# A change to a kernel

A Trainium2 kernel in Tile. Each change is traced through the code before it is run; then its result is given, and at the end why.

## The inputs

From the reference program:

~~~python
D_MODEL = 1024
BATCH = 1
SEQ = 1024
DEPTH = 1
CHUNK = 64
HEAD_DIM = 64
M_HEADS = 4
R_HEADS = 6
W_HEADS = 6
M_WIDTH = M_HEADS * HEAD_DIM
R_WIDTH = R_HEADS * HEAD_DIM
W_WIDTH = W_HEADS * HEAD_DIM
MIX_WIDTH = M_WIDTH + R_WIDTH + W_WIDTH
CONV_WIDTH = 4
W_LORA = 64
A_LORA = 64
G_LORA = 128
D_FF = -(-8 * D_MODEL // (3 * 256)) * 256
M_COLS = 4 * M_WIDTH + 2 * M_HEADS
R_COLS = 4 * R_WIDTH
W_COLS = 3 * W_WIDTH + W_LORA + A_LORA + G_LORA
P_COLS = M_COLS + R_COLS + W_COLS
RMS_EPS = 1e-6
HEAD_LN_EPS = 1e-5
RWKV_LN_EPS = 64e-5
ROPE_BASE = 10000.0
M_INIT = -1e30
kernel_name = "hybrid_mlstm_retention_rwkv7_trunk"
_first_inputs = setup_inputs
_narrow_inputs = setup_inputs
~~~

The reference program's inputs, by name, type and shape:

~~~text
x: float32 [1, 1024, 1024]
w_in: float32 [1, 1024, 3976]
ln1_g: float32 [1, 1024]
ln2_g: float32 [1, 1024]
lnf_g: float32 [1024]
m_conv: float32 [1, 4, 512]
m_b_i: float32 [1, 4]
m_b_f: float32 [1, 4]
m_ln_g: float32 [1, 256]
rw_mu: float32 [1, 1408]
rw_w0: float32 [1, 384]
rw_w_up: float32 [1, 64, 384]
rw_a0: float32 [1, 384]
rw_a_up: float32 [1, 64, 384]
rw_g_up: float32 [1, 128, 384]
rw_k_k: float32 [1, 384]
rw_k_a: float32 [1, 384]
rw_r_k: float32 [1, 384]
rw_ln_g: float32 [1, 384]
rw_ln_b: float32 [1, 384]
w_out: float32 [1, 1024, 1024]
w_gate: float32 [1, 1024, 2816]
w_up: float32 [1, 1024, 2816]
w_down: float32 [1, 2816, 1024]
~~~

## The kernel

This version passes the check below. Parts that the changes do not touch are left out, as marked.

~~~python
import math
from contextlib import ExitStack, nullcontext
from itertools import chain
import numpy as np
import concourse.bass as bass
import concourse.tile as tile
from concourse import mybir
from concourse._compat import with_exitstack
F32 = mybir.dt.float32
F32R = mybir.dt.float32r
AF = mybir.ActivationFunctionType
ALU = mybir.AluOpType
AX = mybir.AxisListType
PSUM = bass.MemoryType.PSUM
DRAM = bass.MemoryType.DRAM
P = 128
T = 1024
D = 1024
HF = 512
KT = 8
DH = 64
NC64 = 16
D_FF = 2816
FT = D_FF // P
EDEC = math.exp(-0.5)
M_INIT = -1e30
RMS_EPS = 1e-6
VEC = {}
# ... lines 29 to 35 left out
NVEC = _n
CST = {}
# ... lines 38 to 44 left out
NCST = _n
@with_exitstack
def trunk_kernel(ctx: ExitStack, tc: tile.TileContext, a: dict, out: bass.AP):
    nc = tc.nc
    V, S, G, PE, SY = nc.vector, nc.scalar, nc.gpsimd, nc.tensor, nc.sync
    const = ctx.enter_context(tc.tile_pool(name="const", bufs=1))
    act = ctx.enter_context(tc.tile_pool(name="act", bufs=4))
    dram = ctx.enter_context(tc.tile_pool(name="dram", bufs=1, space=DRAM))
    WRAW, WHL = 3, 4
    wp = ctx.enter_context(tc.tile_pool(name="wp", bufs=1))
    ev = ctx.enter_context(tc.tile_pool(name="ev", bufs=4))
    ps_a = ctx.enter_context(tc.tile_pool(name="ps_a", bufs=3, space=PSUM))
    ps_m = ctx.enter_context(tc.tile_pool(name="ps_m", bufs=3, space=PSUM))
    ps_c = ctx.enter_context(tc.tile_pool(name="ps_c", bufs=2, space=PSUM))
    def acc_tile():
        return ps_a.tile([P, HF], F32, name="acc", tag="acc")
    def misc_tile():
        return ps_m.tile([P, HF], F32, name="misc", tag="misc")
    def chain_tile():
        return ps_c.tile([P, HF], F32, name="chain", tag="chain")
    vec = const.tile([P, NVEC], F32, name="vec")
    SY.dma_start(out=vec, in_=a["vec"])
    def vc(name, i=0):
        lo = VEC[name][0] + i
        return vec[:, lo:lo + 1]
    def cc(name):
        lo, hi = CST[name]
        return cst[:, lo:hi]
    def split_hi(hi, src, scale=1.0):
        S.activation(hi, src, AF.Copy, scale=scale)
    def split_lo(lo, src, hi, eng=None):
        (eng or V).tensor_tensor(lo, src, hi.bitcast(F32), ALU.subtract)
    def w_tile(k, n, name, dtype, bufs):
        return wp.tile([P, 528], dtype, name=name, tag=name, bufs=bufs)[:, 0:k * n].rearrange("p (k c) -> p k c", k=k)
    def w_part(src):
        raw = w_tile(*src.shape[1:], "wraw", F32, WRAW)
        SY.dma_start(out=raw, in_=src)
        return raw
    def w_split(raw, eng=None):
        hi, lo = (w_tile(*raw.shape[1:], n, F32R, WHL) for n in ("whi", "wlo"))
        split_hi(hi, raw)
        split_lo(lo, raw, hi, eng)
        return [(hi[:, j, :], lo[:, j, :]) for j in range(hi.shape[1])]
    def split_parts(parts, eng=None):
        return [w for p in parts for w in w_split(p, eng)]
    def load_w(src, eng=None):
        return split_parts([w_part(src[:, k:k + 4]) for k in (0, 4)], eng)
    def three(ps, w, xh, xl, ks=range(KT)):
        for k in ks:
            hi, lo = w[k]
            PE.matmul(ps, lhsT=hi, rhs=xh[:, k, :], start=(k == 0), stop=False)
            PE.matmul(ps, lhsT=hi, rhs=xl[:, k, :], start=False, stop=False)
            dense[0] = PE.matmul(ps, lhsT=lo, rhs=xh[:, k, :], start=False, stop=(k == KT - 1)).ins
    clock, events = [10.0], {}
    def late(eng):
        return tc.issue_after(next(i for i in reversed(nc.cur_bb.bb.instructions) if i.engine == eng.engine))
    dense = [None]
    def signal(name, after=0.0):
        events[name] = clock[0] + after
    def weave(gens, sharing):
        live = [[0.0, None, g] for g in gens + sharing]
        holder = None
        while live:
            ready = [math.inf if (holder and s is not holder and s[2] in sharing) else
                     max(s[0], events.get(s[1], math.inf)) if s[1] else s[0] for s in live]
            clock[0] = max(clock[0], min(ready))
            s = next(s for s, r in zip(live, ready) if r <= clock[0])
            with nullcontext() if s[2] in sharing or dense[0] is None else tc.issue_after(dense[0]):
                got = next(s[2], None)
            if s is holder:
                holder = None
            if got is None:
                live.remove(s)
            elif isinstance(got, str):
                s[0], s[1] = clock[0], got
            else:
                clock[0] += got[0]
                s[0], s[1] = clock[0] + got[1], None
                if len(got) == 3:
                    holder = s
    QUARTERS = (range(0, 2), range(2, 4), range(4, 6), range(6, 8))
    PART, TOK = 6 * 0.23, 12 * 0.47e-3
    def rms_stats(pool, acc, ntt, tag, dst):
        ps = misc_tile()
        for t in range(ntt):
            for j, s in enumerate(acc):
                PE.matmul(ps[:, t:t + 1], lhsT=s[:, t * P:(t + 1) * P], rhs=ones1, start=(j == 0), stop=(j == len(acc) - 1))
        ms = pool.tile([P, KT], F32, name="ms", tag=f"ms{tag}")
        V.tensor_scalar(ms[:, :ntt], ps[:, :ntt], 1.0 / D, RMS_EPS, ALU.mult, ALU.add)
        G.tensor_tensor(dst[:, :ntt], ms[:, :ntt], neghalf[:, :ntt], ALU.pow)
    def rms_expand(ps, rstd, t0, n):
        for t in range(n):
            PE.matmul(ps[:, t * P:(t + 1) * P], lhsT=rstd[:, t0 + t:t0 + t + 1].broadcast_to([P, P]),
                      rhs=ident, start=True, stop=True)
    two = (0, 1)
    ym_dram = [dram.tile([HF, 256], F32, name=f"ym_dram{h}", tag=f"ym_dram{h}") for h in two]
    yw_dram = [dram.tile([2, P, HF], F32, name=f"yw_dram{h}", tag=f"yw_dram{h}") for h in two]
    gate_dram = [dram.tile([6, P, HF], F32, name=f"gate_dram{h}", tag=f"gate_dram{h}") for h in two]
    add_dram = [dram.tile([3, P, HF], F32, name=f"add_dram{h}", tag=f"add_dram{h}") for h in two]
    mqk_dram = [dram.tile([4, P, HF], F32, name=f"mqk_dram{h}", tag=f"mqk_dram{h}") for h in two]
    v_dram = [dram.tile([HF, 2048], F32, name=f"v_dram{h}", tag=f"v_dram{h}") for h in two]
    GT = const.tile([P, 2, KT, 4], F32, name="GT")
    rstd = const.tile([P, KT], F32, name="rstd_x")
    rdec = const.tile([P, KT, 6], F32, name="rdec")
    rhalf = const.tile([P, KT], F32, name="rhalf")
    RS = const.tile([P, T], F32, name="RS")
    def rows_of(q):
        return slice(q * 64, (q + 1) * 64)
    big = ctx.enter_context(tc.tile_pool(name="big", bufs=2))
    ph1 = ctx.enter_context(ExitStack())
    sb = ph1.enter_context(tc.tile_pool(name="sb", bufs=1, reuse_waits="tile"))
    at = ph1.enter_context(tc.tile_pool(name="at", bufs=1, reuse_waits="tile"))
    NT = 9
    LAT, CHAIN, INV, ATT, NORM, MIX = (1.2, 1.6), 3.4, 28.0, 4.0, 4.0, 1.6
    def tmp(shape=None, name="t"):
        t = sb.tile([P, 520], F32, name=name, tag="t", bufs=NT)
        if shape is None:
            return t[:, 0:HF]
        n = int(np.prod(shape[1:]))
        v = t[:shape[0], 0:n]
        if len(shape) == 3:
            v = v.rearrange("p (a b) -> p a b", b=shape[2])
        return v
    def etmp(n=HF, name="e"):
        return ev.tile([P, 516], F32, name=name, tag="ev")[:, 0:n]
    xh, xl = zip(*([act.tile([P, KT, HF], F32R, name="act", tag="act") for _ in two] for _ in two))
    raw = [big.tile([P, KT, HF], F32, name="x_raw", tag="E") for _ in two]
    cst = const.tile([P, NCST], F32, name="cst")
    def load_x(h, k, n=2):
        SY.dma_start(out=raw[h][:, k:k + n], in_=a["xT"][:, k:k + n, h * HF:(h + 1) * HF])
    def w_cm(idx):
        return [w_part(a["w_cm"][idx][:, k:k + 4]) for k in (0, 4)]
# ... lines 177 to 184 left out
    first += [w_cm(2), [sb.tile([P, KT, P], F32, name="first_w", tag="kb")]]
# ... lines 186 to 189 left out
    neghalf = const.tile([P, 16], F32, name="neghalf")
    G.memset(neghalf, -0.5)
    ones1 = const.tile([P, 1], F32, name="ones1")
    S.activation(ones1, neghalf[:, 0:1], AF.Copy, scale=-2.0)
    omu = const.tile([P, 11], F32, name="omu")
    V.tensor_scalar(omu, vec[:, VEC["mu"][0]:VEC["mu"][1]], -1.0, 1.0, ALU.mult, ALU.add)
    hka = const.tile([P, 3], F32, name="hka")
    V.tensor_scalar(hka, vec[:, VEC["k_a"][0]:VEC["k_a"][1]], 0.5, None, ALU.mult)
    oka = const.tile([P, 3], F32, name="oka")
    V.tensor_scalar(oka, vec[:, VEC["k_a"][0]:VEC["k_a"][1]], -0.5, 1.0, ALU.mult, ALU.add)
    hw0 = const.tile([P, 3], F32, name="hw0")
    V.tensor_scalar(hw0, vec[:, VEC["w0"][0]:VEC["w0"][1]], 0.5, None, ALU.mult)
    ha0 = const.tile([P, 3], F32, name="ha0")
    V.tensor_scalar(ha0, vec[:, VEC["a0"][0]:VEC["a0"][1]], 0.5, None, ALU.mult)
    up = sb.tile([P, 384], F32, name="up", tag="up")
    SY.dma_start(out=up, in_=a["wa_up"])
    sums = [[tmp(name="sqa") for _ in two] for _ in two]
    def split_x(h, k):
        xt, hi = raw[h][:, k, :], xh[h][:, k, :]
        S.activation(hi, xt, AF.Copy, scale=vc("ln1_g", k))
        V.scalar_tensor_tensor(xl[h][:, k, :], in0=xt, scalar=vc("ln1_g", k), in1=hi.bitcast(F32),
                               op0=ALU.mult, op1=ALU.subtract)
    def square_x(h, k):
        xt, acc = raw[h][:, k, :], sums[h][k % 2]
        sq = tmp(name="sq") if k > 1 else acc
        S.activation(sq, xt, AF.Square)
        if k > 1:
            (V if k % 2 else G).tensor_tensor(acc, acc, sq, ALU.add)
    def x_steps():
        for k in range(KT):
            if k < 4:
                square_x(0, 2 * k)
                square_x(0, 2 * k + 1)
            split_x(1, k)
            if k > 3:
                square_x(1, k - 4)
            yield
        for k in range(4, KT):
            square_x(1, k)
            yield
    def scale_x():
        h = len(scaled)
        scaled.append(h)
        rms_stats(sb, sums[h], 4, "a", rstd[:, 4 * h:4 * h + 4])
        ps = misc_tile()
        rms_expand(ps, rstd, 4 * h, 4)
        S.copy(out=RS[:, h * HF:(h + 1) * HF], in_=ps)
        if h:
            G.tensor_scalar(rhalf, rstd, 0.5, None, ALU.mult)
            G.tensor_tensor(rdec, rstd.unsqueeze(2).broadcast_to([P, KT, 6]),
                            cc("kdec").unsqueeze(1).broadcast_to([P, KT, 6]), ALU.mult)
# ... lines 241 to 248 left out
    w_hi, w_lo = (sb.tile([P, KT, P], F32R, name="first_hl", tag="X", bufs=2) for _ in two)
# ... lines 250 to 252 left out
    def proj(*tiles, ws=None, between=iter(())):
        ws = ws or [load_w(a["w_cm"][idx], V) for idx, _ in tiles]
        for h in range(2):
            for (idx, done), w in zip(tiles, ws):
                ps = acc_tile()
                for ks in QUARTERS:
                    three(ps, w, xh[h], xl[h], ks)
                    next(between, None)
                    if ks.stop < KT:
                        yield PART, 0.0, True
                done(h, ps)
                yield (PART, 0.0, True) if h == 0 or w is not ws[-1] else (PART, 0.0)
    def evict(ps, h, dst):
        if h == len(scaled):
            scale_x()
        V.tensor_tensor(dst, ps, RS[:, h * HF:(h + 1) * HF], ALU.mult)
    carries = sb.tile([P, 11], F32, name="carry", tag="carry")
    def shift_mix(idx, alloc_p, alloc_m, done):
        carry = carries[:, idx:idx + 1]
        def mix(h, ps):
# ... lines 273 to 280 left out
            m = alloc_m()
            S.activation(m, p[:, 1:HF + 1], AF.Copy, scale=omu[:, idx:idx + 1])
            V.scalar_tensor_tensor(m, in0=p[:, 0:HF], scalar=vc("mu", idx), in1=m, op0=ALU.mult, op1=ALU.add)
            done(h, m)
        return idx, mix
    wa = []
    def take_wa(h, m):
        S.activation(m[0:64, :], m[0:64, :], AF.Tanh)
        wa.append(m)
    rkv = {}
    def rwkv_proj():
        rp = lambda: tmp((P, HF + 1), "rp")
        tiles = [shift_mix(0, rp, lambda: sb.tile([P, HF], F32, name="wa", tag="wa", bufs=2), take_wa)]
        for i in range(3):
            if i:
                yield f"taken{i - 1}"
            for n, j in (("r", 2), ("k", 5), ("v", 8)):
                def take(h, m, n=n, i=i):
                    rkv[n, i, h] = m
                    if n == "v":
                        signal(f"rkv{i}{h}", 1.5)
                tiles.append(shift_mix(j + i, rp, tmp, take))
            if i == 0:
                yield from proj(*tiles[:3], ws=first, between=x_steps())
# ... lines 305 to 307 left out
            tiles = []
    c3 = lambda z: z.rearrange("p (c t) -> p c t", t=64)
    hv, hv_E = {}, {}
    def rwkv_prep():
        for i in range(3):
            for h in range(2):
                yield f"rkv{i}{h}"
                if i:
                    yield f"chain{i - 1}{h}"
                yield from rwkv_half(i, h, *(rkv[n, i, h] for n in "rkv"))
    def rwkv_half(i, h, r, k, v):
        ch = slice(i * P, (i + 1) * P)
        pa = misc_tile()
        PE.matmul(pa, lhsT=up[64:128, ch], rhs=wa[h][64:128, :], start=True, stop=True)
        pw = misc_tile()
        PE.matmul(pw, lhsT=up[0:64, ch], rhs=wa[h][0:64, :], start=True, stop=True)
        th = tmp(name="th")
        S.activation(th, pa, AF.Tanh, scale=0.5, bias=ha0[:, i:i + 1])
        kk = tmp(name="kk")
        S.activation(kk, k, AF.Copy, scale=vc("k_k", i))
        t1 = tmp(name="t1")
        S.activation(t1, kk, AF.Square)
        pn = misc_tile()
        for t in range(4):
            PE.matmul(pn[:, 2 * t:2 * t + 2], lhsT=t1[:, t * P:(t + 1) * P], rhs=cc("ind"), start=True, stop=True)
        rn = sb.tile([P, 8], F32, name="rn", tag="rn")
        V.tensor_scalar(rn, pn[:, 0:8], 1e-24, None, ALU.max)
        G.tensor_tensor(rn, rn, neghalf[:, 0:8], ALU.pow)
        yield 2.6, 4.0
        S.activation(t1, th, AF.Identity, scale=hka[:, i:i + 1], bias=oka[:, i:i + 1])
        V.tensor_tensor(k, k, t1, ALU.mult)
        V.scalar_tensor_tensor(t1, in0=r, scalar=vc("r_k", i), in1=k, op0=ALU.mult, op1=ALU.mult)
        pb = misc_tile()
        PE.matmul(pb, lhsT=cc("bones"), rhs=t1, start=True, stop=True)
        V.tensor_tensor(t1, pb, v, ALU.mult)
        S.activation(t1, t1, AF.Identity, bias=vc("ln_b", i))
        SY.dma_start(out=add_dram[h][i], in_=t1)
        X = sb.tile([P, 8, 2, 64], F32, name="X", tag="X", bufs=2)
        pt = misc_tile()
        for t in range(4):
            PE.matmul(pt[:, t * P:(t + 1) * P], lhsT=v[:, t * P:(t + 1) * P], rhs=cc("center"), start=True, stop=True)
        p4 = pt.rearrange("p (t q d) -> p t q d", t=4, q=2)
        S.copy(out=X[64:128, 1::2, 0, :], in_=p4[64:128, :, 0, :])
        S.copy(out=X[0:64, 0::2, 1, :], in_=p4[0:64, :, 1, :])
        S.copy(out=X[64:128, 0::2, 0, :], in_=p4[0:64, :, 0, :])
        S.copy(out=X[0:64, 1::2, 1, :], in_=p4[64:128, :, 1, :])
        cs = tmp(name="cs")
        S.activation(cs, pw, AF.Tanh, scale=0.5, bias=hw0[:, i:i + 1])
        V.tensor_scalar(cs, cs, 0.5, 0.5, ALU.mult, ALU.add)
        for z in (slice(z, z + P) for z in range(0, HF, P)):
            V.tensor_tensor_scan(cs[:, z], data0=cc("reset"), data1=cs[:, z], initial=0.0, op0=ALU.mult, op1=ALU.add)
        er = tmp((P, 8, 65), "er")
        G.memset(er[:, :, 0:1], 1.0)
        S.activation(er[:, :, 1:65], c3(cs), AF.Exp, scale=-EDEC)
        ek = cs
        S.activation(ek, cs, AF.Exp, scale=EDEC)
        if h:
            signal(f"taken{i}", 3.0)
        yield 2.0, 6.0
        pe = misc_tile()
        for t in range(4):
            for q in range(2):
                PE.matmul(pe[rows_of(q), t * P:(t + 1) * P],
                          lhsT=rn[:, 2 * t + q:2 * t + q + 1].broadcast_to([P, 64]), rhs=ident,
                          start=True, stop=True)
# ... lines 373 to 375 left out
        E = big.tile([P, 8, 2, 256], F32, name="E", tag="E")
        kb = sb.tile([P, 8, 2, 64], F32, name="kb", tag="kb")
        for q in range(2):
            rows = rows_of(q)
            V.tensor_tensor(kb[rows, :, q, :], c3(th)[rows], c3(ek)[rows], ALU.mult)
            V.tensor_tensor(kb[rows, :, 1 - q, :], c3(k)[rows], c3(ek)[rows], ALU.mult)
            V.tensor_tensor(E[rows, :, q, 128:192], c3(kk)[rows], er[rows, :, 0:64], ALU.mult)
            G.tensor_tensor(E[rows, :, q, 192:256], c3(r)[rows], er[rows, :, 1:65], ALU.mult)
        yield 1.2, 7.0
        for c0 in range(0, 8, 4):
            grams = [misc_tile().rearrange("p (c x) -> p c x", c=4) for _ in two]
            for c in range(4):
                for q, g4 in enumerate(grams):
                    rows = rows_of(q)
                    PE.matmul(g4[:, c, :], lhsT=kb[rows, c0 + c, :, :].rearrange("p a t -> p (a t)"),
                              rhs=E[rows, c0 + c, q, 128:256], start=True, stop=True)
            for q, g4 in enumerate(grams):
                rows, orow = rows_of(q), rows_of(1 - q)
                cs4 = slice(c0, c0 + 4)
                msk = cc("mask_k").unsqueeze(1).broadcast_to([P, 4, 64])
                V.tensor_tensor(E[orow, cs4, q, 192:256], g4[rows, :, 0:64], msk[rows], ALU.mult)
                V.tensor_tensor(E[orow, cs4, q, 128:192], g4[orow, :, 0:64], msk[orow], ALU.mult)
                V.tensor_tensor(E[:, cs4, q, 64:128], g4[:, :, 64:128],
                                cc("mask_r").unsqueeze(1).broadcast_to([P, 4, 64]), ALU.mult)
        dl = sb.tile([P, 8], F32, name="dl", tag="dl", bufs=3)
# ... lines 401 to 404 left out
        yield 2.2, 4.0
        V.tensor_tensor(kb, kb, er[:, :, 64:65].unsqueeze(3).broadcast_to([P, 8, 2, 64]), ALU.mult)
        for c0 in range(0, 8, 4):
            pt = misc_tile()
            for c in range(4):
                PE.transpose(out=pt[:, c * P:(c + 1) * P], in_=kb[:, c0 + c, :, :].rearrange("p a t -> p (a t)"),
                             identity=ident)
            S.copy(out=E[:, c0:c0 + 4, :, 0:64], in_=pt.rearrange("p (c q d) -> p c q d", c=4, q=2))
        hv[i, h] = dict(E=E, X=X, dl=dl)
        signal(f"prep{i}{h}", 1.0)
        yield 1.0, 1.0
    blk = lambda q, b: slice((1 - q) * 64 + b * 32, (1 - q) * 64 + b * 32 + 32)
    col = lambda b: slice(192 + b * 32, 224 + b * 32)
    lane = lambda g: slice(32 * g, 32 * g + 32)
    def rwkv_inverse_issue(i, h, E):
        ab_d = dram.tile([2, 2, 8, 32, 32], F32, name="ab_d", tag=f"ab_d{i}{h}")
        for q in range(2):
            for b in range(2):
                SY.dma_start(out=ab_d[b, q].rearrange("c s t -> s c t"), in_=E[blk(q, b), :, q, col(b)])
        return ab_d
    def rwkv_inverse():
        for i in range(3):
            for h in range(2):
                yield f"ab{i}{h}"
                E, ab_d = hv_E[i, h]
                MN = sb.tile([P, 32, 32], F32, name="MN", tag="MN")
                R = sb.tile([P, 8, 32], F32, name="R", tag="R")
# ... lines 432 to 435 left out
                tv = ev.tile([P, 516], F32, name="rt", tag="ev")[:, 0:480].rearrange("p (s t) -> p s t", t=32)
                with late(V):
                    V.tensor_tensor(tv, mf[:, 34:34 + 15 * 66:66].unsqueeze(2).broadcast_to([P, 15, 32]), MN[:, 2:31:2], ALU.mult)
                V.tensor_tensor(MN[:, 1:30:2], MN[:, 1:30:2], tv, ALU.add)
                for u in range(1, 31, 2):
                    n, w = (u + 4) // 4, 31 - u
                    tv = sb.tile([P, 256], F32, name="rt", tag="tq", bufs=2)[:, 0:2 * n * w].rearrange("p (s j t) -> p s j t", j=2, t=w)
# ... lines 443 to 447 left out
                r_d = dram.tile([2, 2, 8, 32, 32], F32, name="r_d", tag=f"r_d{i}{h}")
# ... lines 449 to 452 left out
                T11, Q = (sb.tile([P, 8, 32], F32, name="tq", tag="tq", bufs=2) for _ in two)
                for q in range(2):
                    for b in range(2):
                        SY.dma_start(out=E[blk(q, b), :, q, col(b)], in_=r_d[b, q].rearrange("c s t -> s c t"))
                yield 0.0, 9.0
                for q in range(2):
                    with late(V):
                        V.transpose(out=T11[blk(q, 0)], in_=E[blk(q, 0), :, q, col(0)])
                pqr = misc_tile()
                q3, r3 = (pqr[:, z:z + 256].rearrange("p (c t) -> p c t", c=8) for z in (0, 256))
                for c in range(8):
                    for q in range(2):
                        PE.matmul(q3[blk(q, 1), c, :], lhsT=E[blk(q, 0), c, q, col(1)], rhs=T11[blk(q, 0), c, :],
                                  start=True, stop=True)
                for q in range(2):
# ... lines 468 to 476 left out
    def rwkv_chain():
        for i in range(3):
            yield from rwkv_chain_pair(i)
    def rwkv_chain_pair(i):
        st = None
        for h in range(2):
# ... lines 483 to 485 left out
            for c in range(8):
                if c == 7 and h == 0:
                    yield f"prep{i}1"
                if c % 4 == 0:
                    if len(yws) > 1:
                        yield f"out{len(yws) - 2}"
                    yw = sb.tile([P, 4, 64], F32, name="yw", tag="yw", bufs=2)
                    var = sb.tile([P, 4], F32, name="yvar", tag="yvar", bufs=2)
                first, last = h == 0 and c == 0, h == 1 and c == 7
                if first:
                    st = sb.tile([P, 64], F32, name="st", tag="st", bufs=2)
                    G.memset(st, 0.0)
                    for q in range(2):
                        G.memset(X[rows_of(q), 0, q, :], 0.0)
                chn = chain_tile()
                pm = sb.tile([P, 64], F32, name="pm", tag="pm", bufs=2)
                for q in range(2):
                    PE.matmul(chn[rows_of(1 - q), 0:64], lhsT=E[:, c, q, 128:192], rhs=X[:, c, q, :],
                              start=True, stop=True, skip_group_check=True)
                S.copy(out=pm, in_=chn[:, 0:64])
                yield 0.4, LAT[0]
                for q in range(2):
                    PE.matmul(chn[rows_of(q), 64:128], lhsT=E[rows_of(1 - q), c, q, 192:256], rhs=pm[rows_of(1 - q), :],
                              start=False, stop=True, skip_group_check=True)
                for q in range(2):
                    d, o = rows_of(q), rows_of(1 - q)
                    PE.matmul(chn[o, 192:256], lhsT=E[d, c, q, 192:256], rhs=st[d, :], start=False, stop=False,
                              skip_group_check=True)
# ... lines 514 to 516 left out
                for q in range(2):
                    if not last:
                        PE.matmul(chn[rows_of(q), 128:192], lhsT=E[:, c, q, 0:64], rhs=X[:, c, q, :], start=False, stop=True,
                                  skip_group_check=True)
                for q in range(2):
                    PE.matmul(chn[rows_of(1 - q), 192:256], lhsT=E[:, c, q, 64:128], rhs=X[:, c, q, :], start=False, stop=True,
                              skip_group_check=True)
                if not last:
                    nX, n = (X, c + 1) if c < 7 else (hv[i, 1]["X"], 0)
                    nst = sb.tile([P, 64], F32, name="st", tag="st", bufs=2)
                    for q in range(2):
                        d = rows_of(q)
                        V.scalar_tensor_tensor(nX[d, n, q, :], in0=st[d, :], scalar=dl[d, c:c + 1],
                                               in1=chn[d, 128:192], op0=ALU.mult, op1=ALU.add)
                        G.tensor_copy(nst[d, :], nX[d, n, q, :])
                S.copy(out=yw[:, c % 4, :], in_=chn[:, 192:256])
                S.activation(sb.tile([P, 64], F32, name="ysq", tag="ysq"), chn[:, 192:256], AF.Square,
# ... lines 534 to 543 left out
    def rwkv_out():
        yield "gate"
        for i in range(3):
            for h in range(2):
                yield f"prep{i}{h}"
                for b in range(2):
                    n = 4 * i + 2 * h + b
                    sl = slice(b * 256, b * 256 + 256)
                    gate = lambda: sb.tile([P, 256], F32, name="gate", tag="gate", bufs=2)
# ... lines 553 to 578 left out
    def rwkv_gate():
        gup = a_tile("gup")
        SY.dma_start(out=gup, in_=a["g_up"])
        def take(h, s):
            S.activation(s, s, AF.Tanh, scale=0.5)
            V.tensor_scalar(s, s, 0.5, 0.5, ALU.mult, ALU.add)
            for i in range(3):
                pg = misc_tile()
                PE.matmul(pg, lhsT=gup[:, i * P:(i + 1) * P], rhs=s, start=True, stop=True)
                for w in range(2):
                    g = etmp(name="g")
                    S.activation(g, pg, AF.Copy, scale=1.0 if w else vc("ln_g", i))
                    SY.dma_start(out=gate_dram[h][3 * w + i], in_=g)
# ... lines 592 to 594 left out
    def mlstm_proj(j):
        carry = sb.tile([P, 3], F32, name="carry3", tag="carry3", bufs=2)
# ... lines 597 to 616 left out
    def tok_proj(g, ts=range(KT)):
# ... lines 618 to 622 left out
        for part in [w_part(a[f"w_tm{g}"][:, k:k + 2]) for k in range(0, KT, 2)]:
            if nv:
                heads = part[:, :, 0:64 * nv].rearrange("p k (h d) -> p k h d", d=64)
                mean = sb.tile([P, 2, nv], F32, name="wmean", tag="wmean", bufs=2)
# ... lines 627 to 630 left out
        for t in ts:
# ... lines 632 to 634 left out
            if g in (2, 3, 4):
                rot = at.tile([P, P], F32, name="rot", tag="rot", bufs=2)
# ... lines 637 to 673 left out
    def a_tile(name, n=384, parts=P):
        return at.tile([P, 384], F32, name=name, tag="a", bufs=11)[0:parts, 0:n]
    def mlstm_gates():
# ... lines 677 to 686 left out
        S.activation(t0, t0, AF.Ln, bias=1.0)
# ... lines 688 to 691 left out
        bl_d = dram.tile([2, 32], F32, name="bl_d", tag="bl_d")
        SY.dma_start(out=bl_d[0].unsqueeze(1), in_=t1[:, P - 1:P])
        SY.dma_start(out=bl_d[1].unsqueeze(1), in_=gf[:, P - 1:P])
        m2 = at.tile([4, 2, 8], F32, name="m2", tag="m2")
        for w in range(2):
            SY.dma_start(out=m2[:, w], in_=bl_d[w].rearrange("(c h) -> h c", h=4))
        mp = at.tile([4, 9], F32, name="mp4", tag="mp4")
# ... lines 699 to 701 left out
        mp_d = dram.tile([32], F32, name="mp_d", tag="mp_d")
        SY.dma_start(out=mp_d.rearrange("(c h) -> h c", h=4), in_=mp[:, 0:8])
        mpl = at.tile([32, 1], F32, name="mpl", tag="mpl")
# ... lines 705 to 707 left out
        ng = at.tile([32, 1], F32, name="ngl", tag="ngl")
        V.tensor_scalar(ng, t1[:, P - 1:P], -1.0, None, ALU.mult)
        g_d = dram.tile([32, P], F32, name="g_d", tag="g_d")
        SY.dma_start(out=g_d, in_=t1)
        V.tensor_tensor(gf, gf, t1, ALU.add)
        S.activation(gf, gf, AF.Exp, scale=-1.0)
        S.activation(gi, t1, AF.Exp, scale=-1.0, bias=mpl)
        S.activation(t0, gg, AF.Exp, bias=ng)
        V.tensor_scalar(t0, t0, 0.125, None, ALU.mult)
        dec = at.tile([32, 1], F32, name="dec", tag="dec")
        S.activation(dec, mpl, AF.Exp, bias=ng)
        d_d = dram.tile([32], F32, name="d_d", tag="d_d")
        SY.dma_start(out=d_d.unsqueeze(1), in_=dec)
        decr = at.tile([P, 8, 2], F32, name="decr", tag="decr")
        dfull = at.tile([P, 32], F32, name="dfull", tag="dfull")
# ... lines 723 to 726 left out
        tok = at.tile([P, 4, 8, 4], F32, name="gtok", tag="gtok")
# ... lines 728 to 730 left out
        S.copy(out=tok, in_=pt[:, 0:P].rearrange("p (w c h) -> p w c h", w=4, c=8))
        mg.update(g_d=g_d, decr=decr, gs=tok[:, 0], emr=tok[:, 1], iw=tok[:, 2], sw=tok[:, 3])
    CS, RR = {}, {}
    def head_norm(y, n, eps, sq, gate):
        S.activation(sq, y, AF.Square)
        var = sb.tile([P, 8], F32, name="var", tag="var", bufs=2)[:, 0:n]
        V.tensor_reduce(var, sq, AX.X, ALU.add)
        norm_factor(y, var, n, eps)
        G.tensor_tensor(y, y, gate, ALU.mult)
    def norm_factor(y, var, n, eps):
        V.tensor_scalar(var, var, 1.0 / 64, eps, ALU.mult, ALU.add)
        G.tensor_tensor(var, var, neghalf[:, 0:n], ALU.pow)
        G.tensor_tensor(y, y, var.unsqueeze(2).broadcast_to([P, n, 64]), ALU.mult)
    def chunk_of(c):
        return c // 4, slice((c % 4) * P, (c % 4) * P + P)
    def mlstm_load(c):
# ... lines 747 to 750 left out
        MV = a_tile("MV", 260).rearrange("p (h d) -> p h d", h=4)
# ... lines 752 to 759 left out
    def mlstm_weights(c, ws):
        for q, w in enumerate(ws):
            G.tensor_tensor(w, w, cc("causal").unsqueeze(1).broadcast_to([P, 2, P]), ALU.add)
    def mlstm_exps(c, ws):
        for q, w in enumerate(ws):
            for p in range(2):
                hd = 2 * p + q
                S.activation(w[:, p, :], w[:, p, :], AF.Exp, scale=-1.0, bias=mg["gs"][:, c, hd:hd + 1])
    def mlstm_chunk(c, qT, kT, MV, ws):
# ... lines 769 to 794 left out
        if c < KT - 1:
# ... lines 796 to 806 left out
            nw = at.tile([P, 2, 65], F32, name="CS", tag="CS", bufs=2)
# ... lines 808 to 815 left out
    def mlstm_finish(c, hh, og):
        h2, sl = chunk_of(c)
        y = hh[:, :, 0:64]
        dn = at.tile([P, 4], F32, name="dn", tag="dn", bufs=2)
        V.scalar_tensor_tensor(dn, in0=hh[:, :, 64], scalar=-1.0, in1=hh[:, :, 64], op0=ALU.mult, op1=ALU.max)
        V.tensor_tensor(dn, dn, mg["emr"][:, c, :], ALU.max)
        V.reciprocal(dn, dn)
        V.tensor_tensor(y, y, dn.unsqueeze(2).broadcast_to([P, 4, 64]), ALU.mult)
        head_norm(y, 4, 1e-5, a_tile("ysq", 256).rearrange("p (h d) -> p h d", d=64), og.rearrange("p (h d) -> p h d", d=64))
        SY.dma_start(out=ym_dram[h2][sl].rearrange("p (h d) -> p h d", d=64), in_=y)
    def ret_load(c):
        h2, sl = chunk_of(c)
        tiles = []
        for w in range(3):
            z = a_tile("rqkv"[0] + "qkv"[w])
            SY.dma_start(out=z, in_=v_dram[h2][sl, 512 + 384 * w:896 + 384 * w])
            tiles.append(z)
        return tiles
    def ret_chunk(c, qt, kt, RV):
# ... lines 835 to 866 left out
        if c < KT - 1:
# ... lines 868 to 873 left out
            nw = at.tile([P, 3, 64], F32, name="RR", tag="RR", bufs=2)
# ... lines 875 to 881 left out
    def ret_finish(c, y):
        h2, sl = chunk_of(c)
        rg = a_tile("rg").rearrange("p (h d) -> p h d", d=64)
        SY.dma_start(out=rg, in_=v_dram[h2][sl, 1664:2048].rearrange("p (h d) -> p h d", d=64))
        head_norm(y, 6, 1e-5, a_tile("ysq").rearrange("p (h d) -> p h d", d=64), rg)
    def ret_store(c, y):
        h2, sl = chunk_of(c)
        yh, yl = yT[h2]
        pt = misc_tile()
        for p in range(3):
            PE.transpose(out=pt[:, p * P:(p + 1) * P], in_=y[:, 2 * p:2 * p + 2, :].rearrange("p h d -> p (h d)"), identity=ident)
        p3 = pt[:, 0:384].rearrange("p (k t) -> p k t", k=3)
        split_hi(yh[:, 2:5, sl], p3)
        split_lo(yl[:, 2:5, sl], p3, yh[:, 2:5, sl])
    yT, x2, sqa2, h2h, h2l = [], [], [], [], []
    x2_dram = [dram.tile([KT, P, HF], F32, name=f"x2_dram{h}", tag=f"x2_dram{h}") for h in two]
# ... lines 898 to 936 left out
        def rest():
            if d == 0:
                sqa2.append(etmp(name="sqa2"))
                S.activation(sqa2[h], r, AF.Square)
            else:
                sq = etmp(name="sq2")
                S.activation(sq, r, AF.Square)
                G.tensor_tensor(sqa2[h], sqa2[h], sq, ALU.add)
            S.activation(x[:, d, :], r, AF.Copy, scale=vc("ln2_g", d))
# ... lines 946 to 949 left out
    def load_residual(h):
        x2.append(big.tile([P, KT, HF], F32, name=f"x2_{h}", tag="E"))
        for d in range(KT):
            SY.dma_start(out=x2[h][:, d, :], in_=a["xT"][:, d, h * HF:(h + 1) * HF])
    def out_proj():
        yield "normed0"
        load_residual(0)
        for d in range(KT):
            w = load_w(a["w_out"][d])
            for n, _ in enumerate(out_tile(0, d, w)):
                if n < 3:
                    yield PART, 0.0, True
            yield PART, 0.0
        yield "normed1"
    def second_norm(h, after=1):
        for _ in range(after):
            yield
        rs = const.tile([P, 4], F32, name=f"rs{h}", tag=f"rs{h}")
        rms_stats(const, [sqa2[h]], 4, f"b{h}", rs)
        for _ in range(4):
            yield
        pr = misc_tile()
        rms_expand(pr, rs, 0, 4)
        S.copy(out=RS[:, h * HF:(h + 1) * HF], in_=pr)
    def fillers():
# ... lines 975 to 987 left out
        for h in range(2):
# ... lines 989 to 992 left out
            yT.append([act.tile([P, KT, HF], F32R, name="act", tag="act") for _ in two])
            signal(f"proj{h}", 5.0)
    def attention():
        def weigh(t, args):
            if len(args) == 4:
                with late(G):
                    mlstm_weights(t, args[-1])
        def exps(t, args):
            if len(args) == 4:
                with late(S):
                    mlstm_exps(t, args[-1])
# ... lines 1004 to 1040 left out
    with ExitStack() as ph3:
        sb = ph3.enter_context(tc.tile_pool(name="sb3", bufs=1, reuse_waits="tile"))
        act2 = ph3.enter_context(tc.tile_pool(name="act2", bufs=3, reuse_waits="tile"))
        NPRE, AHEAD = 1, 3
        op = {}
        def act2_tile():
            return act2.tile([P, KT, HF], F32R, name="act2", tag="act2")
        def split(n, ks, src):
            hi, lo = op[n]
            split_hi(hi[:, ks, :], src)
            split_lo(lo[:, ks, :], src, hi[:, ks, :])
        def first_half():
            z0 = x2[0]
            for k in range(KT):
                split(1 + k // 4, k % 4, z0[:, k, :])
                if k % 2:
                    yield
        def second_half(d):
            z0, z1 = x2
            k = d % 4
            if d < 4:
                V.tensor_tensor(z0[:, k, :], z1[:, k, :], z0[:, k, :], ALU.subtract)
                split(5, k, z0[:, k, :])
                return
            G.tensor_tensor(z1[:, k, :], z1[:, d, :], z1[:, k, :], ALU.subtract)
            V.tensor_tensor(z0[:, k, :], z1[:, d, :], z0[:, k, :], ALU.subtract)
            split(3, k, z1[:, d, :])
            split(6, k, z0[:, k, :])
            G.tensor_tensor(z0[:, d, :], z0[:, k, :], z0[:, d, :], ALU.subtract)
        def product(ps, n, w, start, stop, between=iter(())):
            hi_x, lo_x = op[n]
            for k in range(4):
                hi, lo = w[k]
                PE.matmul(ps, lhsT=hi, rhs=hi_x[:, k, :], start=(start and k == 0), stop=False, skip_group_check=True)
                PE.matmul(ps, lhsT=hi, rhs=lo_x[:, k, :], start=False, stop=False, skip_group_check=True)
                PE.matmul(ps, lhsT=lo, rhs=hi_x[:, k, :], start=False, stop=(stop and k == 3), skip_group_check=True)
                if k % 2:
                    next(between, None)
        def factor(h):
            return RS[:, h * HF:(h + 1) * HF]
        def store(h, f, t):
            SY.dma_start(out=a_dram[h][:, f, :], in_=t)
        a_dram = [dram.tile([P, FT, HF], F32, name=f"a_dram{h}", tag=f"a_dram{h}") for h in two]
        pre, direct = {}, {}
        DIRECT = range(FT - 4, FT)
        raws = (a["w_gate"], a["w_up"])
        state, silus = {}, []
        def wino(j, m):
            raw = {}
            def load():
                r = sb.tile([P, 4, HF], F32, name="rg", tag="rg", bufs=2)
                for i in two:
                    SY.dma_start(out=r[:, 2 * i:2 * i + 2, :], in_=raws[m][2 * j + i].rearrange("p (z k) c -> p z (k c)", z=2))
                raw.update({11: r[:, 0, :], 12: r[:, 1, :], 21: r[:, 2, :], 22: r[:, 3, :]})
            def split(z):
                return w_split(z.rearrange("p (k c) -> p k c", k=4))
            def sums():
                a11, a12, a21, a22 = (raw[z] for z in (11, 12, 21, 22))
                s1 = raw["s1"] = etmp(name="s1") if first == 1 else sb.tile([P, HF], F32, name="s1x", tag="s1x", bufs=2)
                G.tensor_tensor(s1, a21, a22, ALU.add)
                G.tensor_tensor(a21, a11, a21, ALU.subtract)
                yield split(s1) if first == 1 else None
                G.tensor_tensor(a11, s1, a11, ALU.subtract)
                if first == 5:
                    G.tensor_tensor(a12, a12, a11, ALU.subtract)
                yield
            def early():
                load()
                for _ in sums():
                    pass
# ... lines 1111 to 1129 left out
            def finish(t, z, h, i):
                if m == 0:
                    V.tensor_tensor(t, z, factor(h), ALU.mult)
                    silus.append(t)
                else:
                    g = st["g", h, i]
                    (G if (h, i) == (1, 1) else V).tensor_tensor(g, g, z, ALU.mult)
                    if h == 0 and 2 * j + i in DIRECT:
                        direct[2 * j + i] = g
                    else:
                        store(h, 2 * j + i, g)
            def mult(n, w):
                if n == order[0]:
                    if m == 0:
                        st["work"] = big.tile([P, KT, HF], F32, name="work", tag="E")
                    t = [st["work"][:, 4 * m + z, :] for z in range(4)]
                    st[m] = dict(zip(("s1", "s5", "v", "w"), t))
                    st[m]["p"] = {}
                    if j < NPRE:
                        st[m]["s1"] = pre[j, m]
                e = st[m]
                p = e["p"]
                if n == 1:
                    p["A"] = acc_tile()
                elif n == 5:
                    p["F"] = acc_tile()
                elif n in (6, 7, 4):
                    p[n] = misc_tile()
                ps = {1: "A", 2: "A", 5: "F", 3: "F"}.get(n, n)
                ps = p[ps]
                product(ps, n, w, n not in (2, 3), True, steps)
                if n in (1, 5):
                    copy = S.copy(out=e[f"s{n}"], in_=ps)
                    with tc.issue_after(copy.ins):
                        for t in silus[:2 * n]:
                            S.activation(t, t, AF.Silu)
                    del silus[:2 * n]
                elif n == 6:
                    V.tensor_tensor(e["v"], e["s1"], ps, ALU.add)
                    if j >= NPRE:
                        if m == 0:
                            st["g", 0, 0] = e["s1"]
                        finish(e["s1"], p["A"], 0, 0)
                elif n == 7:
                    V.tensor_tensor(e["w"], e["v"], ps, ALU.add)
                    V.tensor_tensor(e["v"], e["v"], p["F"], ALU.add)
                    if m == 0:
                        st["g", 1, 0] = e["v"]
                    finish(e["v"], e["v"], 1, 0)
                    G.tensor_tensor(e["s5"], e["w"], e["s5"], ALU.add)
                    if m == 0:
                        st["g", 1, 1] = e["s5"]
                    finish(e["s5"], e["s5"], 1, 1)
                elif n == 4:
                    V.tensor_tensor(e["w"], e["w"], ps, ALU.subtract)
                    if m == 0:
                        st["g", 0, 1] = e["w"]
                    finish(e["w"], e["w"], 0, 1)
            return [(lambda n=n: prep(n), lambda w, n=n: mult(n, w)) for n in order], early
        GROUPS = (slice(0, 8), slice(8, 16), slice(16, FT))
        ah, fetched = {}, {}
        def fetch(h, f, n=4):
            r = fetched[h, f] = sb.tile([P, 4, HF], F32, name="rg", tag="rg", bufs=2)
            SY.dma_start(out=r[:, 0:n, :], in_=a_dram[h][:, f:f + n, :])
        def take(h, g, parts=None):
            gs = GROUPS[g]
            act_tile = lambda: act.tile([P, KT, HF], F32R, name="act", tag="act")
            if parts is None or parts.start == 0:
                ah[h, "t", g] = [new() for new in ((act_tile, act_tile), (act2_tile, act2_tile), (act2_tile, act_tile))[g]]
            hi, lo = ah[h, "t", g]
            for f in range(gs.start, gs.stop, 4)[parts or slice(None)]:
                here = [y for y in range(f, min(f + 4, gs.stop)) if h == 0 and y in DIRECT]
                n = min(4, gs.stop - f) - len(here)
                if n:
                    if (h, f) not in fetched:
                        fetch(h, f, n)
                    r = fetched.pop((h, f))
                parts = [(f + z, 2, r[:, z:z + 2, :]) for z in range(0, n, 2)] + [(y, 1, direct[y].unsqueeze(1)) for y in here]
                for y, m, src in parts:
                    o = slice(y - gs.start, y - gs.start + m)
                    split_hi(hi[:, o, :], src)
                    split_lo(lo[:, o, :], src, hi[:, o, :])
                    for z in range(m):
                        ah[h, y + z] = hi[:, o.start + z, :], lo[:, o.start + z, :]
        x3 = {}
        def final(h, sl, sqa):
            n = sl.stop - sl.start
            yield
            rs = sb.tile([P, 4], F32, name="rsc", tag="rsc", bufs=2)
            rms_stats(sb, sqa, n // P, "c", rs)
            yield
            pr = misc_tile()
            rms_expand(pr, rs, 0, n // P)
            yield
            for d in range(KT):
                o = wp.tile([P, 528], F32, name="o", tag=("whi", "wlo")[d % 2], bufs=WHL)[:, 0:n]
                V.scalar_tensor_tensor(o, in0=x3[h][:, d, sl], scalar=vc("lnf_g", d), in1=pr[:, 0:n], op0=ALU.mult, op1=ALU.mult)
                SY.dma_start(out=out[d * P:(d + 1) * P, h * HF + sl.start:h * HF + sl.stop], in_=o)
                if d % 2:
                    yield
        sqa3 = {}
        def down(h, d, sl):
            box = {}
            def mult(f0, w):
                if f0 == 0:
                    box["ps"] = chain_tile()
                    SY.dma_start(out=x3[h][:, d, sl], in_=x2_dram[h][d][:, sl])
                ps = box["ps"][:, 0:sl.stop - sl.start]
                for z, (hi, lo) in enumerate(w):
                    f = f0 + z
                    hi_a, lo_a = ah[h, f]
                    PE.matmul(ps, lhsT=hi, rhs=hi_a[:, sl], start=(f == 0), stop=False)
                    PE.matmul(ps, lhsT=hi, rhs=lo_a[:, sl], start=False, stop=False)
                    PE.matmul(ps, lhsT=lo, rhs=hi_a[:, sl], start=False, stop=(f == FT - 1))
                    if z % 2:
                        next(ends[0], None)
                if h == 0 and d == KT - 1 and f0 + 4 in (8, 16, 24):
                    take(1, f0 // 8)
                if f0 + 4 < FT:
                    return
                x = x3[h][:, d, sl]
                t = etmp(sl.stop - sl.start, "dn")
                V.tensor_tensor(t, ps, factor(h)[:, sl], ALU.mult)
                V.tensor_tensor(x, x, t, ALU.add)
                if d == 0:
                    sqa3[h] = sb.tile([P, HF], F32, name="sqa3", tag="pre", bufs=2 * NPRE)
                sqa = sqa3[h][:, sl]
                sq = etmp(sl.stop - sl.start, "sq3") if d else sqa
                S.activation(sq, x, AF.Square)
                if 0 < d < KT - 1:
                    V.tensor_tensor(sqa, sqa, sq, ALU.add)
                if d == KT - 1:
                    for _ in ends[0]:
                        pass
                    ends[0] = final(h, sl, [sqa, sq])
            return [(lambda f=f: w_split(w_part(a["w_down"][d][:, f:min(f + 4, FT)])), lambda w, f=f: mult(f, w))
                    for f in range(0, FT, 4)]
        ends = [iter(())]
        pairs = [wino(j, m) for j in range(FT // 2) for m in two]
        load_residual(1)
        hi0, lo0 = (act.tile([P, KT, HF], F32R, name="act", tag="act") for _ in two)
        t15, t15l, t6 = (act2_tile() for _ in range(3))
        op.update({1: (hi0[:, 0:4], lo0[:, 0:4]), 2: (hi0[:, 4:8], lo0[:, 4:8]), 5: (t15[:, 0:4], t15l[:, 0:4]),
# ... lines 1273 to 1275 left out
        held = []
        for d in range(KT):
# ... lines 1278 to 1280 left out
            w = ahead
            if d in two:
                pairs[d][1]()
            if d == 2:
# ... lines 1285 to 1288 left out
        t7, t4 = (act.tile([P, KT, HF], F32R, name="act", tag="act") for _ in two)
        op.update({7: (t7[:, 0:4], t7[:, 4:8]), 4: (t4[:, 0:4], t4[:, 4:8])})
        def last_operands():
            for z, n, k0 in ((x2[1], 7, 0), (x2[0], 4, 4)):
                for k in range(4):
                    split(n, k, z[:, k0 + k, :])
                    yield
        steps = chain(steps, last_operands())
        for j in range(NPRE):
            ws = [load_w(raw[2 * j]) for raw in raws]
            ps = []
            for m in two:
                ps.append(acc_tile())
                product(ps[m], 1, ws[m][0:4], True, True, steps)
                pre[j, m] = sb.tile([P, HF], F32, name="pre", tag="pre", bufs=2 * NPRE)
                copy = S.copy(out=pre[j, m], in_=ps[m])
                if j == m == 0:
                    with tc.issue_after(copy.ins):
                        held[0]()
                        second_half(KT - 1)
            g = etmp(name="g11")
            for m in two:
                product(ps[m], 2, ws[m][4:8], False, True, steps)
                if m == 0:
                    V.tensor_tensor(g, ps[m], factor(0), ALU.mult)
                    S.activation(g, g, AF.Silu)
                else:
                    V.tensor_tensor(g, g, ps[m], ALU.mult)
                    store(0, 2 * j, g)
        items = [item for pair, _ in pairs for item in pair]
        last = len(items)
        every = slice(0, HF)
        for h in two:
            for d in range(KT):
                parts = [every] if h == 0 or d < KT - 1 else [slice(0, 256), slice(256, HF)]
                for sl in parts:
                    items += down(h, d, sl)
        ready = []
        for i in range(len(items) + AHEAD):
            if i < len(items):
                ready.append(items[i][0]())
            i -= AHEAD
            if i < 0:
                continue
            items[i][1](ready[i])
            ready[i] = None
            if i == last - 9:
                fetch(0, 0)
            if i in (last - 5, last - 4):
                take(0, i - last + 5)
            elif i in (last - 1, last + 1):
                take(0, 2, slice((i - last + 1) // 2, (i - last + 1) // 2 + 1))
            if i == last - 1:
                for h in two:
                    x3[h] = big.tile([P, KT, HF], F32, name="x3", tag="E")
        for _ in ends[0]:
            pass
def _constants():
    f = np.float32
    c = np.zeros((P, NCST), f)
    def put(name, val):
        lo, hi = CST[name]
        c[:, lo:hi] = np.asarray(val, f).reshape(P, hi - lo)
# ... lines 1352 to 1368 left out
    rot = np.concatenate([cos, cos, -sin, sin], axis=1).reshape(KT, P, P).transpose(1, 0, 2)
    return c, np.ascontiguousarray(rot, f)
def _layout(inp):
    g = {k: np.asarray(v) for k, v in inp.items()}
    ar = {}
    ar["xT"] = np.ascontiguousarray(g["x"][0].T.reshape(KT, P, T).transpose(1, 0, 2))
    w = g["w_in"][0]
    def tiles(cols):
        return w[:, cols].reshape(KT, P, -1).transpose(1, 0, 2)
# ... lines 1378 to 1389 left out
    for n in ("w_gate", "w_up"):
        ar[n] = np.ascontiguousarray(g[n][0].reshape(KT, P, FT, P).transpose(2, 1, 0, 3))
    ar["w_down"] = np.ascontiguousarray(g["w_down"][0].reshape(FT, P, KT, P).transpose(2, 1, 0, 3))
    vec = np.zeros((P, NVEC), np.float32)
    def put(name, val):
        lo, hi = VEC[name]
        vec[:, lo:hi] = val
    col = lambda v: v.reshape(-1, P).T
    put("ln1_g", col(g["ln1_g"][0]))
    put("ln2_g", col(g["ln2_g"][0]))
# ... lines 1400 to 1406 left out
    vec[0:32, VEC["b_i"][0]] = np.tile(g["m_b_i"][0], 8)
    vec[0:32, VEC["b_f"][0]] = np.tile(g["m_b_f"][0], 8)
# ... lines 1409 to 1411 left out
def kernel(**inputs):
# ... lines 1413 to 1417 left out
    for name, v in ar.items():
        arrays[f"in_{name}"] = v
        aps[name] = nc.dram_tensor(f"in_{name}", v.shape, mybir.dt.from_np(v.dtype), kind="ExternalInput").ap()
    o = nc.dram_tensor("out_T", (D, T), F32, kind="ExternalOutput").ap()
# ... lines 1422 to 1426 left out
~~~

## The check

Each version is built for the chip and then run in the instruction-level simulator with its race detector on. The run must end, and the outputs must be finite and agree with the reference within bounds. A version can fail by a data race, a semaphore race, a deadlock, NaN or inf, wrong values, a read of memory that it has not written, or a refusal by the build. The simulator fills memory that was never written with NaN and refuses most reads of bytes that still belong to an earlier tile. Tile gives a tile its slot at its first write; tiles of one tag take their slots in the order in which the code first writes them, while other ready work may be reordered; a deadlock over slots is found when the kernel is built.

## Change 1, to the kernel above

~~~diff
--- before.py
+++ after.py
@@ -99,6 +99,12 @@
     def late(eng):
         return tc.issue_after(next(i for i in reversed(nc.cur_bb.bb.instructions) if i.engine == eng.engine))
     dense = [None]
+    def alternate(*rows):
+        prev = None
+        for pair in zip(*rows):
+            with nullcontext() if prev is None else tc.issue_after(prev):
+                for mm in pair:
+                    prev = mm().ins
     def signal(name, after=0.0):
         events[name] = clock[0] + after
     def weave(gens, sharing):
@@ -323,6 +329,8 @@
         PE.matmul(pw, lhsT=up[0:64, ch], rhs=wa[h][0:64, :], start=True, stop=True)
         th = tmp(name="th")
         S.activation(th, pa, AF.Tanh, scale=0.5, bias=ha0[:, i:i + 1])
+        cs = tmp(name="cs")
+        S.activation(cs, pw, AF.Tanh, scale=0.5, bias=hw0[:, i:i + 1])
         kk = tmp(name="kk")
         S.activation(kk, k, AF.Copy, scale=vc("k_k", i))
         t1 = tmp(name="t1")
@@ -351,8 +359,6 @@
         S.copy(out=X[0:64, 0::2, 1, :], in_=p4[0:64, :, 1, :])
         S.copy(out=X[64:128, 0::2, 0, :], in_=p4[0:64, :, 0, :])
         S.copy(out=X[0:64, 1::2, 1, :], in_=p4[64:128, :, 1, :])
-        cs = tmp(name="cs")
-        S.activation(cs, pw, AF.Tanh, scale=0.5, bias=hw0[:, i:i + 1])
         V.tensor_scalar(cs, cs, 0.5, 0.5, ALU.mult, ALU.add)
         for z in (slice(z, z + P) for z in range(0, HF, P)):
             V.tensor_tensor_scan(cs[:, z], data0=cc("reset"), data1=cs[:, z], initial=0.0, op0=ALU.mult, op1=ALU.add)
@@ -384,11 +390,9 @@
         yield 1.2, 7.0
         for c0 in range(0, 8, 4):
             grams = [misc_tile().rearrange("p (c x) -> p c x", c=4) for _ in two]
-            for c in range(4):
-                for q, g4 in enumerate(grams):
-                    rows = rows_of(q)
-                    PE.matmul(g4[:, c, :], lhsT=kb[rows, c0 + c, :, :].rearrange("p a t -> p (a t)"),
-                              rhs=E[rows, c0 + c, q, 128:256], start=True, stop=True)
+            gram = lambda q, c: PE.matmul(grams[q][:, c, :], lhsT=kb[rows_of(q), c0 + c, :, :].rearrange("p a t -> p (a t)"),
+                                          rhs=E[rows_of(q), c0 + c, q, 128:256], start=True, stop=True)
+            alternate(*([lambda q=q, c=c: gram(q, c) for c in range(4)] for q in two))
             for q, g4 in enumerate(grams):
                 rows, orow = rows_of(q), rows_of(1 - q)
                 cs4 = slice(c0, c0 + 4)
@@ -458,6 +462,7 @@
                 for q in range(2):
                     with late(V):
                         V.transpose(out=T11[blk(q, 0)], in_=E[blk(q, 0), :, q, col(0)])
+                yield 0.0, 1.5
                 pqr = misc_tile()
                 q3, r3 = (pqr[:, z:z + 256].rearrange("p (c t) -> p c t", c=8) for z in (0, 256))
                 for c in range(8):
@@ -1263,7 +1268,7 @@
                         pass
                     ends[0] = final(h, sl, [sqa, sq])
             return [(lambda f=f: w_split(w_part(a["w_down"][d][:, f:min(f + 4, FT)])), lambda w, f=f: mult(f, w))
-                    for f in range(0, FT, 4)]
+                    for f in ((0, 4, 8, 16, 12, 20) if (h, d) == (0, 0) else range(0, FT, 4))]
         ends = [iter(())]
         pairs = [wino(j, m) for j in range(FT // 2) for m in two]
         load_residual(1)
@@ -1334,10 +1339,9 @@
             ready[i] = None
             if i == last - 9:
                 fetch(0, 0)
-            if i in (last - 5, last - 4):
-                take(0, i - last + 5)
-            elif i in (last - 1, last + 1):
-                take(0, 2, slice((i - last + 1) // 2, (i - last + 1) // 2 + 1))
+            for n, (g, z) in {last - 5: (0, 0), last - 4: (1, 0), last - 1: (2, 0), last: (1, 1), last + 1: (2, 1)}.items():
+                if i == n:
+                    take(0, g, slice(z, z + 1) if g else None)
             if i == last - 1:
                 for h in two:
                     x3[h] = big.tile([P, KT, HF], F32, name="x3", tag="E")
~~~

### Trace

1. The diff, in order.
 - `alternate(*rows)`: new helper that chains PE instructions by `tc.issue_after(prev)`; it owns no buffer.
 - `rwkv_half`: `cs = tmp(name="cs")` and its Tanh out of `pw` move ahead of `kk` and `t1`. Pool `sb`, tag "t", `bufs=NT`, NT = 9; PSUM tag "misc", 3 banks.
 - The old `cs` lines, after the copies into X, are removed.
 - Gram matmuls go through `alternate`; two misc banks, operands kb and E.
 - `rwkv_inverse`: a `yield 0.0, 1.5` between the T11 transposes and `pqr = misc_tile()`.
 - `down`: order (0,4,8,16,12,20) for (h,d) = (0,0).
 - Main loop: `take` is called at other items; tags act, act2, rg.

2. `alternate`. `zip` gives (q0,c),(q1,c) for c = 0..3, the old order. On the first pair `prev` is None; afterwards each pair is issued after the last matmul of the previous one. The edges always point backwards on one queue, so they form no cycle. The lambdas bind q and c by default arguments, and `gram` is called inside the same c0 trip, so `grams` and `c0` are the current ones. Each q has its own bank, and every matmul keeps `start=True, stop=True` on disjoint columns. The arithmetic is unchanged.

3. The early Tanh. `pw` is written by the matmul just above it, `hw0` is written in the preamble, and one PSUM input into SBUF is legal for ScalarE. The Trainium skill's PSUM page makes the danger two engines on one bank and quadrant at once; `pw` has its matmul writer and then its ScalarE reader, a dependency on one tile that Tile orders. The bank is released sooner than before. The values of cs are the same, since `V.tensor_scalar(cs, cs, 0.5, 0.5, ...)` still follows. Data is sound here; slots remain to be counted.

4. Slots of tag "t", old order. A half holds r, k, v and allocates th, kk, t1, then cs, er. `proj` runs h outside, so r, k, v of the other half can also be live: 6. With th, kk, t1 that makes 9, exactly NT. cs then waits for a release. t1 ends at the DMA to `add_dram` and v ends at the `center` matmuls; neither needs another "t" tile. Two slots come free and cs and er fit.

5. Slots, new order. With the same six live, th, cs, kk make 9, and t1 is the tenth. Which of the nine could be released before t1 is written?
 - k is multiplied by t1 after `S.activation(t1, th, AF.Identity, ...)`, and read again for kb.
 - r is read with `in1=k` into t1, and later for E.
 - v is read by `V.tensor_tensor(t1, pb, v, ALU.mult)`.
 - th is read for kb, kk for E after er, and cs for er and ek; er is allocated after t1.
 - r, k, v of the other half end in `rwkv_half(i, 1, ...)`, whose own th comes later in the tag.
 None can be released. If all six are allocated first, the slots deadlock.

6. Can all six come first? Take i = 0. v of h = 0 signals `rkv00` at clock c, for c+1.5. `proj` yields PART = 1.38, issues one more quarter, and at c+2.76 the prep is ready, assuming it stands in the first list given to `weave` (the call is in omitted lines). r of h = 1 is then not yet evicted. Live: 3+4 = 7, then rp and r make 9. The k eviction waits for t1 or v, which stage 2 frees without a new "t" tile. No deadlock at i = 0.

7. Take i = 1. `rwkv_prep` has `if i: yield f"chain{i - 1}{h}"`, so half (1,0) also waits for the chain over half (0,0). The projection waits only for `taken0`, signalled in stage 2 of half (0,1), plus 3.0. Once begun, its `True` yields make it holder of the sharing list: 2 × 3 tiles × 4 quarters × 1.38 = 33 µs of model time. Measured from the start of prep (0,0): its stages sum to about 31, so prep (0,1) reaches its signal near 38 and `taken0` falls near 41. The projection could end near 74, or later if a filler holds the list.

8. The chain. Grams of (0,0) end near 23 on the same scale. INV = 28 models only part of the inverse, giving about 51 at the earliest. Eight chunks at CHAIN = 3.4 alone give 27, so the chain's half ends near 78 at the earliest, and the new `yield 0.0, 1.5` in the inverse delays that slightly. Thus r, k, v of (1,1) would be emitted before half (1,0) begins. The estimate leaves at least a few µs, but the lines that emit `chain00` and the fillers' holds are left out; work of other generators also moves the clock. For i = 2, `taken1` follows the start of half (1,1), and `chain10` needs the inverse and chain of (1,0): by the same sums the projection again ends first. There are two opportunities, both leaning the same way.

9. Does reordering by the scheduler rescue it? Tiles of one tag are first written in code order, so half (i,1) cannot obtain its tiles ahead of t1. No.

10. The inverse's yield. T11 is written before it and read after it by the q3 matmuls; tag "tq" shows only this generator's rt, T11 and Q in the printed lines. Other generators may take misc banks in the gap, while pqr is allocated after it. Harmless.

11. `down` (0,0): f0 = 0 starts the accumulation and f = 21, in the f0 = 20 item, stops it. The item with 20 is still last, so the tail after `if f0 + 4 < FT` runs once. Items last..last+5 need f = 0,4,8,16,12,20. Takes: group 0 at last-5, 8..11 at last-4, 16..19 at last-1, 12..15 at last, 20..21 at last+1. Items last+2, +3, +4, +5 each find their keys. A slice starting at 1 reuses `ah[h, "t", g]`, allocated by the slice starting at 0. For f = 20 both tiles are direct, n = 0 and r is not read. rg fetches follow one another with splits between, within 2 slots. act and act2 are allocated in the same group order, and x3 still follows `take(0, 2, slice(0, 1))`, which reads direct 18 and 19. Closed.

12. Weighing. The data paths are sound; the loop edits close by their indices. One fault stands: t1 has become the tenth tile of a nine-slot tag whenever both halves' r, k, v precede a first half. It depends on emission order whose signals are partly unseen, but printed costs put the projection ahead of the chain at i = 1 and i = 2. The forecast is a slot deadlock found at build, with real doubt about the timing.

Verdict before the run: it deadlocks (chance of passing: 40 in 100).

### Result

The version deadlocked.

~~~text
DeadlockException: Deadlock detected!
Tile t1_2396 (needed by I-2397, InstActivation from kernel.py::337) is waiting for a slot of tag 't' of pool 'sb' (bufs=9); all of that tag's slots are held by cs_2392, kk_2394, t_1296, t_1352, t_1396, t_1477, t_1543, t_1648, th_2390.
Tile gate_2431 (needed by I-2433, InstDMACopy from kernel.py::559) is waiting for a slot of tag 'gate' (without tag= or offset=, a tile's tag is its name) of pool 'sb' (bufs=2); all of that tag's slots are held by gate_1962, gate_1966.
Tile whi_3363 (needed by I-3365, InstActivation from kernel.py::74) is waiting for a slot of tag 'whi' (without tag= or offset=, a tile's tag is its name) of pool 'wp' (bufs=4); all of that tag's slots are held by whi_2760, whi_2764, whi_2768, whi_2772.
Tile wraw_3361 (needed by I-3362, InstDMACopy from kernel.py::81) is waiting for a slot of tag 'wraw' (without tag= or offset=, a tile's tag is its name) of pool 'wp' (bufs=3); all of that tag's slots are held by wraw_3355, wraw_3357, wraw_3359.
Tile rot_3162 (needed by I-3163, InstDMACopy from kernel.py::642) is waiting for a slot of tag 'rot' (without tag= or offset=, a tile's tag is its name) of pool 'at' (bufs=2); all of that tag's slots are held by rot_2941, rot_3071.
Tile yw_2908 (needed by I-3040, InstTensorCopy from kernel.py::537) is waiting for a slot of tag 'yw' (without tag= or offset=, a tile's tag is its name) of pool 'sb' (bufs=2); all of that tag's slots are held by yw_1873, yw_2357.
Tile acc_3223 (needed by I-3226, InstMatmult from kernel.py::644) is waiting for a slot of tag 'acc' (without tag= or offset=, a tile's tag is its name) of pool 'ps_a' (bufs=3); all of that tag's slots are held by acc_2940, acc_3070, acc_3161.
If the tiles on a line above must be live at the same time, raise bufs= for their tag or give some of them another tag.
  line 1426, in kernel: with tile.TileContext(nc) as tc:
~~~

## Trying a fix

Step 5 found this fault, and steps 7 and 8 its timing. The message's first line names t1_2396 as the tenth tile: th_2390, cs_2392, kk_2394 and six `t_` tiles fill `bufs=9`. The cs write must follow t1's last use, yet can stay ahead of the X copies.

~~~diff
--- before.py
+++ after.py
@@ -330,6 +330,4 @@
         th = tmp(name="th")
         S.activation(th, pa, AF.Tanh, scale=0.5, bias=ha0[:, i:i + 1])
-        cs = tmp(name="cs")
-        S.activation(cs, pw, AF.Tanh, scale=0.5, bias=hw0[:, i:i + 1])
         kk = tmp(name="kk")
         S.activation(kk, k, AF.Copy, scale=vc("k_k", i))
@@ -351,4 +349,6 @@
         S.activation(t1, t1, AF.Identity, bias=vc("ln_b", i))
         SY.dma_start(out=add_dram[h][i], in_=t1)
+        cs = tmp(name="cs")
+        S.activation(cs, pw, AF.Tanh, scale=0.5, bias=hw0[:, i:i + 1])
         X = sb.tile([P, 8, 2, 64], F32, name="X", tag="X", bufs=2)
         pt = misc_tile()
~~~

Six outer tiles plus th, kk and t1 make nine. cs and er then take the slots that t1 leaves after its DMA and v leaves after the center matmuls; neither release needs another tile of tag "t". The tag's order is again the passing kernel's, and the Tanh out of `pw` still stands ahead of pt in the code. No space is added. The remaining risk is a second fault in the reordered takes or the changed weave timing. Chance of passing: 87 in 100.

The patched version passed the check.

The pass confirms that the slots of tag "t" close and that the other edits build. It was not run on a chip. The patch cures the fault but gives up part of the change: the Tanh out of `pw` leaves the first stage and stays ahead only of the `center` matmuls and the X copies. "The cs write must follow t1's last use" is too strong: within tag "t" its first write need only follow t1's.

## Why change 1 failed

The rule that decides is in the check's statement: tiles of one tag are first written in code order. A tile therefore cannot step past t1, and one coded before t1 must not keep the slot that t1 needs. `cs` lives on for `er` and, as `ek`, for `kb`, all coded after t1. In the passing kernel `cs` came after t1's last reader and v's last reader, so two slots could come free for `cs` and `er`.

On a chip. The build stops while the instructions are being ordered, so no program exists and nothing reaches a chip.

The trace in hindsight. The forecast was right, by the true cause, and step 5 decided it. Step 6 misstates i = 0: `proj(*tiles[:3], ws=first, between=x_steps())` runs wa, r and k over both halves, and v comes only after it, in left-out lines. So r and k of h = 1 are likely evicted when `rkv00` is signalled, and the count at t1 is 5 + th, cs, kk, t1 = 9, not 7 followed by rp and r; its conclusion, no deadlock at i = 0, still follows. Steps 6 to 8 estimated emission order from the printed yields and from INV and CHAIN, whose uses are in left-out lines, as is the call to `weave`. The result settles the doubt left there: six t tiles, by their ids, were made before `th_2390`. The message does not say which i, and the margin of a few µs that was computed stays unconfirmed. Steps 10 and 11 closed edits that the patched version keeps, and it passes.

To carry over. When a tile's first write is moved earlier within a shared tag, recount the live tiles at each later first write of that tag, including tiles another generator already holds for the next half. Check which of them can end before that write.
